# A change to a kernel

A Trainium2 kernel in Tile. Each change is traced through the code before it is run; then its result is given, and at the end why.

## The inputs

From the reference program:

~~~python
D_MODEL = 1024
BATCH = 1
SEQ = 1024
DEPTH = 1
GRID_W = 64
CTX_LEN = 256
EPS = 1e-6
SSD_HEADS = 16
SSD_HEAD_DIM = 64
SSD_INNER = SSD_HEADS * SSD_HEAD_DIM
SSD_GROUPS = 2
SSD_HPG = SSD_HEADS // SSD_GROUPS
SSD_STATE = 128
SSD_CONV = 3
SSD_CHUNK = 128
BC_WIDTH = SSD_GROUPS * SSD_STATE
XBC_WIDTH = SSD_INNER + 2 * BC_WIDTH
DA_HEADS = 4
DA_QK_DIM = 64
DA_V_DIM = 2 * DA_QK_DIM
DA_INNER = DA_HEADS * DA_V_DIM
Q_BLOCK = 128
ROPE_BASE = 10000.0
ROPE_AXIS_DIM = DA_QK_DIM // 2
MIX_WIDTH = SSD_INNER + DA_INNER
SPLITS = (SSD_INNER,
          SSD_INNER + XBC_WIDTH,
          SSD_INNER + XBC_WIDTH + 2 * SSD_HEADS,
          SSD_INNER + XBC_WIDTH + 2 * SSD_HEADS + DA_INNER,
          SSD_INNER + XBC_WIDTH + 2 * SSD_HEADS + 2 * DA_INNER)
IN_WIDTH = SPLITS[-1] + DA_INNER
D_FF = 2816
FFN_CONV = 3
kernel_name = 'hybrid_ssd_diffattn_dit_block'
F32 = jnp.float32
_first_inputs = setup_inputs
~~~

The reference program's inputs, by name, type and shape:

~~~text
x: float32 [1, 1024, 1024]
c: float32 [1, 1024]
ctx: float32 [1, 256, 1024]
c_ctx: float32 [1024]
w_mod: float32 [1, 1024, 6144]
b_mod: float32 [1, 6144]
norm1_g: float32 [1, 1024]
w_in: float32 [1, 1024, 4128]
conv_w: float32 [1, 3, 1536]
conv_b: float32 [1, 1536]
a_log: float32 [1, 2, 16]
dt_bias: float32 [1, 2, 16]
d_skip: float32 [1, 2, 16]
ssd_norm_g: float32 [1, 1024]
lam_q1: float32 [1, 64]
lam_k1: float32 [1, 64]
lam_q2: float32 [1, 64]
lam_k2: float32 [1, 64]
subln_g: float32 [1, 128]
w_out: float32 [1, 1536, 1024]
norm2_g: float32 [1, 1024]
w_up: float32 [1, 1024, 5632]
ffn_conv_w: float32 [1, 3, 2816]
ffn_conv_b: float32 [1, 2816]
w_down: float32 [1, 2816, 1024]
final_g: float32 [1024]
~~~

## The kernel

This version passes the check below. Parts that the changes do not touch are left out, as marked.

~~~python
import math
from contextlib import ExitStack
import numpy as np
import concourse.bass as bass
import concourse.tile as tile
from concourse import mybir
F32 = mybir.dt.float32
F32R = mybir.dt.float32r
AF = mybir.ActivationFunctionType
ALU = mybir.AluOpType
AX = mybir.AxisListType
PSUM = bass.MemoryType.PSUM
DRAM = bass.MemoryType.DRAM
P = 128
D = 1024
KT = D // P
SEQ = 1024
CTX = 256
TOK = SEQ + CTX
NT = TOK // P
CT = CTX // P
NL = SEQ // P
NH = 16
HD = 64
INNER = 1024
NG = 2
NS = 128
DA_H = 4
QK = 64
VD = 128
FF = 2816
NJ = FF // P
EPS = 1e-6
LAM_INIT = 0.8 - 0.6 * math.exp(-0.3 * 0)
GRID_W = 64
A_FILL = 0.9
ENG_B = "ppppdp"
ENG_R = "pdppdp"
LAG = 1
O_LO = "vvvv"
DG_ACT = (0, 1)
V_FIRST = 0
WM_AHEAD = 4
DEC_ACT = ()
TOK_LAG = 2
PP_BUFS = 2
VPS = 4
M_RATE = 1, 1, 1
WM_BUFS = 4
N_PRE = 4
LATE0 = 4
LATE_N = 8
F32_FROM = 2
WT_ENG = "aad"
AHEAD = 1
G_BUFS = 3
HB_BUFS = 2
Z_BUFS = 2
T_BUFS = 2
S_COST = 3.4
M_COST = 1.2
G_LONG = 3.3
G_A = 1.1
G_B = 2.3
N_EARLY = 2
E_B22 = "gvvv"
E_S1 = "vvvv"
E_T1 = "vvvv"
E_S3 = "vgvv"
E_S2 = "vvvv"
E_T2 = "vvvv"
E_T3 = "vvvv"
E_S4 = "gvvv"
E_T4 = "vgvv"
# ... lines 75 to 81 stand in the diff
D_LO = dict(B11="v", B12="v", B21="v", B22="v", T1="v", T2="v", T3="v", T4="v")
D_W = "ggggggg"
D_S = "gggg"
U_BUFS = 2
Y_STEP0 = 3
B_FILL = 1.1
U_X, U_B, U_C, U_Z, U_Q, U_K = 0, 8, 10, 12, 20, 24
def r32(ap):
    return ap.bitcast(F32)
class Prog:
    def __init__(self, tc, io, dbg=None):
        self.tc, self.nc, self.io, self.dbg = tc, tc.nc, io, dbg or {}
        self.pin = False
    def pool(self, es, name, bufs=1, side="left", space=None):
        kw = dict(name=name, bufs=bufs, reuse_waits="tile")
        if space is not None:
            kw["space"] = space
        if space is None:
            kw["side"] = side
        if space is DRAM:
            kw.pop("reuse_waits")
        return es.enter_context(self.tc.tile_pool(**kw))
    def stat_pool(self, es, name, bufs):
        p = self.pool(es, name, bufs, space=PSUM)
        return lambda n: p.tile([P, 512], F32, tag="st", name=n)
    def split(self, hi, lo, src, lo_eng=None):
        nc = self.nc
        nc.scalar.copy(hi, src)
        (lo_eng or nc.vector).tensor_tensor(out=lo, in0=src, in1=hi, op=ALU.subtract)
    def load_w(self, src, kt=KT, w=P, gain=None):
        nc, wp = self.nc, self.wp
        raw = wp.tile([P, kt, w], F32, tag="raw", bufs=self.w_raw, name="w_raw")
        hi = wp.tile([P, kt, w], F32R, tag="hi", bufs=self.w_split, name="w_hi")
        lo = wp.tile([P, kt, w], F32R, tag="lo", bufs=self.w_split, name="w_lo")
        nc.sync.dma_start(raw, src)
        if gain is not None:
            nc.gpsimd.tensor_tensor(out=raw, in0=raw, in1=gain.unsqueeze(2).broadcast_to([P, kt, w]), op=ALU.mult)
        self.split(hi, lo, raw, nc.gpsimd)
        return hi, lo
    def pe(self, ins):
        if self.pin:
            self.tc.keep_in_program_order(ins)
        return ins
    def mm(self, out, lhsT, rhs, start=True, stop=True):
        self.pe(self.nc.tensor.matmul(out, lhsT=lhsT, rhs=rhs, start=start, stop=stop))
    def mm3(self, out, lhs, rhs, first, last):
        self.mm(out, lhs[0], rhs[0], first, False)
        self.mm(out, lhs[1], rhs[0], False, False)
        self.mm(out, lhs[0], rhs[1], False, last)
    def dense(self, out, w, xhi, xlo, t0, n):
        kt = w[0].shape[1]
        for k in range(kt):
            self.mm3(out, (w[0][:, k, :], w[1][:, k, :]),
                     (xhi[:, k, t0:t0 + n], xlo[:, k, t0:t0 + n]), k == 0, k == kt - 1)
    def col_sums(self, sp, pp, src):
        *_, part = self.col_sum_steps(sp, pp, src, len(src))
        return part
    def col_sum_steps(self, sp, pp, src, n):
        nc = self.nc
        for i, s in enumerate(src):
            m = s.shape[-1]
            sq = sp.tile([P, 512], F32, name="sq", bufs=self.sq_bufs)
            nc.scalar.activation(sq[:, :m], s, AF.Square)
            yield
            if i == 0:
                ps = pp("cs_ps")
            j = i % 4
            self.pe(nc.tensor.matmul(ps[32 * j:32 * j + 32, :m], lhsT=self.ones[:, :32], rhs=sq[:, :m], start=i < 4,
                                     stop=i >= n - 4, tile_position=(0, 32 * j)))
        part = sp.tile([P, 512], F32, name="part", bufs=1)
        nc.scalar.copy(part[:, :m], ps[:, :m])
        yield part[:, :m]
    def col_rstd(self, sp, pp, part, n_feat, s0=None):
        nc = self.nc
        nb = part.shape[-1] // P
        ps = pp("cr_ps")
        rhs = self.inv32[:, 0:2] if s0 is None else self.gsel
        w = 2 if s0 is None else 4
        for b in range(nb):
            self.mm(ps[:, b * w:b * w + w], part[:, b * P:(b + 1) * P], rhs)
# ... lines 162 to 182 left out
        ps = pp("bc_ps")
        ps = ps[:, :nb * P]
        self.mm(ps, self.ones, dg[:, :nb, :].rearrange("p b t -> p (b t)"))
        return ps
    def rstd_steps(self, sp, pp, src, n, n_feat, out=None):
        for part in self.col_sum_steps(sp, pp, src, n):
            yield
        rs = self.col_rstd(sp, pp, part, n_feat)
# ... lines 191 to 200 left out
    def token_rstd(self, sp, pp, src, n_feat):
        *_, out = self.rstd_steps(sp, pp, src, len(src), n_feat)
        return out
    def build(self):
        with ExitStack() as es:
# ... lines 206 to 223 left out
            def ssd_rest():
                self.rest = True
                for _ in sd:
# ... lines 227 to 230 left out
    def run(self, at, filler, fill, drain):
        debt = 0.0
        for tile_no, gap in at:
            debt += fill * gap
            while debt > 0:
                cost = next(filler, None)
# ... lines 237 to 241 left out
    def consts(self, es):
# ... lines 243 to 248 left out
        def ld(name, shape, src=None, eng=None):
            t = cp.tile(shape, F32, name="c_" + name)
            (eng or nc.gpsimd).dma_start(t, io[name] if src is None else src)
# ... lines 252 to 255 left out
        self.masks = ld("masks", [P, 3, P], eng=nc.scalar)
# ... lines 257 to 271 left out
        self.gf = ld("gf", [P, KT])
# ... lines 273 to 319 left out
    def late_loads(self):
# ... lines 321 to 330 left out
        for i, n in enumerate(("lq1", "lk1", "lq2", "lk2")):
            nc.sync.dma_start(lamv[:, i, :], io[n].broadcast_to([P, QK]))
    def startup(self, es):
# ... lines 334 to 350 left out
        def load_x(t):
            for k in range(0, KT, 4):
                sl = (slice(None), slice(k, k + 4), slice(t * 512, (t + 1) * 512))
                nc.sync.dma_start(xl[sl], io["xT"][sl])
        parts = ((1, xc, hc, 0, CTX), (0, xl, hl, 0, 512), (0, xl, hl, 512, 512))
        srcs = [[x[:, k, t0:t0 + n] for k in range(KT)] for v, x, h, t0, n in parts]
        load_x(0)
        pms = []
        def mod_mm(g, k0, k1):
            if k0 == 0:
                pms.append(pp.tile([P, 256], F32, tag="m", name="pm"))
# ... lines 362 to 370 left out
        def mod(g):
# ... lines 372 to 376 left out
            for v in range(2):
# ... lines 378 to 383 left out
                ks = slice(4 * g, 4 * g + 4)
                nc.vector.scalar_tensor_tensor(out=self.amod[:, v, ks], in0=self.modc[:, v, 8 + 4 * g:12 + 4 * g],
                                               scalar=1.0, in1=self.g1[:, ks], op0=ALU.add, op1=ALU.mult)
        def scaled(i, rs):
            for k, xs in enumerate(srcs[i]):
                (nc.gpsimd if k % 3 == 2 else nc.vector).tensor_tensor(out=xs, in0=xs, in1=rs, op=ALU.mult)
        def modulated(g, i):
            v, x, (hi, lo), t0, n = parts[i]
            for k in range(4 * g, 4 * g + 4):
# ... lines 393 to 395 left out
                self.split(hi[:, k, t0:t0 + n], lo[:, k, t0:t0 + n], xa, nc.gpsimd if k % 2 else nc.vector)
# ... lines 397 to 434 left out
    def load_v(self, half):
        nc = self.nc
        raw = self.vwp.tile([P, KT, 272], F32, name="vraw", bufs=1)
        w = [self.vwp.tile([P, KT, 272], F32R, name=f"vw{i}", bufs=2) for i in range(2)]
        nc.sync.dma_start(raw, self.io["wV"][half])
        for k in range(0, KT, 4):
            self.split(w[0][:, k:k + 4, :], w[1][:, k:k + 4, :], raw[:, k:k + 4, :], nc.gpsimd)
        self.vws.append(w)
# ... lines 443 to 470 left out
    def inproj(self, es, e_wp):
# ... lines 472 to 474 left out
        with ExitStack() as e, ExitStack() as e_mp:
            mod_i = iter(range(32))
            def mods(n):
                for _, c in zip(range(n), mod_i):
# ... lines 479 to 491 left out
            with ExitStack() as e2:
# ... lines 493 to 495 left out
                for n, (half, i) in enumerate(order):
                    if n == 2 * n_early:
                        for _ in self.late:
# ... lines 499 to 510 left out
                    if LATE0 <= n < 2 * n_early:
                        for _ in range(LATE_N):
                            next(self.late, None)
# ... lines 514 to 517 left out
                    else:
                        self.split(*vst, pv[:, :256])
                    nc.vector.tensor_copy(dtt[:, half, i, :], pv[:, 256:272])
                    for s, v in enumerate(vst):
# ... lines 522 to 530 left out
            with ExitStack() as e2:
# ... lines 532 to 534 left out
                for pair in range(2):
                    for u0, ctx, dst in ((U_K, True, self.kd), (U_Q, False, self.qd)):
                        (ca, la), (cb, lb) = unit(u0 + 2 * pair, ctx), unit(u0 + 2 * pair + 1, ctx)
                        def put(ab, r, t0, n):
                            hi = rp.tile([P, 512], F32R, name="rhi", bufs=3)
                            lo = rp.tile([P, 512], F32R, name="rlo", bufs=3)
                            if ctx:
                                self.split(hi[:, :n], lo[:, :n], r)
# ... lines 543 to 546 left out
                            for s, t in ((0, hi), (1, lo)):
                                nc.sync.dma_start(r32(dst[pair, :, s, ab, :, t0:t0 + n]), r32(t[:, :n]))
# ... lines 549 to 552 left out
                        for t in range(2):
                            sl = slice(t * 512, (t + 1) * 512)
# ... lines 555 to 562 left out
                        if pair == 0 and ctx:
                            self.dt_prep(pp)
                        else:
                            for _ in range(4):
                                self.decay_prep(gp, *next(prep))
            for a in prep:
                self.decay_prep(gp, *a)
            with ExitStack() as e2:
# ... lines 571 to 585 left out
                for u in range(12):
# ... lines 587 to 591 left out
                    if ctx:
                        late.append((u, y))
# ... lines 594 to 663 left out
    def zproj(self, es):
        nc = self.nc
        zp = self.pool(es, "zp", 2, side="right")
        for u in range(KT):
            w = self.load_w(self.io["wU"][U_Z + u])
            for t in range(2):
                p = self.pm.tile([P, 512], F32, tag="mm", name="pz")
                sl = slice(t * 512, (t + 1) * 512)
# ... lines 672 to 681 left out
    def attention(self, es):
# ... lines 683 to 685 left out
        def load_head(h):
            pair, hh = divmod(h, 2)
            S, K = [], []
            for c in range(2):
                hc = 2 * hh + c
                s = ap.tile([P, SEQ], F32R, name="S")
                nc.sync.dma_start(r32(s), r32(self.qd[pair, hc].rearrange("a b r t -> (a b r) t")))
                k2 = []
                for part in range(2):
                    kt = ap.tile([P, TOK], F32R, name=f"K{part}")
                    for dup in range(2):
                        nc.sync.dma_start(r32(kt[dup * 64:(dup + 1) * 64, :]),
                                          r32(self.kd[pair, hc, part].rearrange("b r t -> (b r) t")))
                    k2.append(kt)
                S.append(s), K.append(k2)
            v = []
            for s in range(1 if h >= F32_FROM else 2):
                vt = ap.tile([P, NT, VD], F32R, name=f"V{s}")
                nc.sync.dma_start(r32(vt), r32(self.vd[h, s]))
                v.append(vt)
            return S, K, v
        def scores(n, c, st):
            h, qt = divmod(n, NL)
            S, K, _ = heads[h]
# ... lines 710 to 714 left out
            acc = self.s0[:, qt, h:h + 1] if c == 0 else st[:, 4:5]
            nc.vector.tensor_reduce(out=st[:, c:c + 1], in_=sc, axis=AX.X, op=ALU.max, negate=True)
            nc.scalar.activation(et, sc, AF.Exp, bias=st[:, c:c + 1], accum_out=acc)
# ... lines 718 to 725 left out
        def transpose(n, w, wt, gi):
# ... lines 727 to 735 left out
            else:
                self.split(hi, lo, tr[:, :m, :])
# ... lines 738 to 752 left out
        wt, done, prev = None, None, None
        for n in range(n_all + 2):
# ... lines 755 to 761 left out
            if done is not None:
                values(*done)
                done = None
# ... lines 765 to 773 left out
            if prev is not None:
                if m % 2 == 0:
                    wt = [[ap.tile([P, 4, 256], F32R, name=f"wt{s}", bufs=4) for s in range(2)] for _ in range(3)]
# ... lines 777 to 780 left out
                if m % 2 == 1:
                    done = (m, wt)
                yield n, G_A if long else G_B
            prev = (n, st, [e0, e1]) if n < n_all else None
    def ssd(self, es):
# ... lines 786 to 801 left out
        def state(d, i, prev, xw, bt):
# ... lines 803 to 805 left out
            for g in range(NG):
                sl = slice(g * 512, (g + 1) * 512)
# ... lines 808 to 831 left out
        def main(c, g):
            i, cs, ks = c + CT, slice(c * P, (c + 1) * P), slice(4 * g, 4 * g + 4)
# ... lines 834 to 848 left out
            def go():
                xg = slice(g * 512, (g + 1) * 512)
# ... lines 851 to 862 left out
                for d, st in ((0, self.Hf), (1, hb)):
# ... lines 864 to 871 left out
                    ts.append(t)
# ... lines 873 to 883 left out
                late.append((yg, zc, ks, cs, e[5]))
                yield M_COST * 0.85
                if len(late) > LAG:
                    yield from finish()
            return go
        def finish():
            yg, zc, ks, cs, e = late.pop(0)
            pt = self.pm.tile([P, 4, P], F32, tag="mm", name="yt")
            for q in range(4):
                self.pe(nc.tensor.transpose(pt[:, q, :], yg[:, q * P:(q + 1) * P], self.ident))
            if e is nc.gpsimd:
                y = sp.tile([P, 4, P], F32, name="yt")
                nc.scalar.copy(y, pt)
            else:
                y = pt
            e.tensor_tensor(out=zc, in0=y, in1=zc, op=ALU.mult)
            nc.sync.dma_start(self.yd[ks, :, cs].rearrange("k p t -> p k t"), zc)
            yield M_COST * 0.43
# ... lines 902 to 904 left out
        for c in range(NL):
            units += [(main, (c, 0)), (main, (c, 1))]
            if c < NL - 1:
                units.append((fwd, (c + CT, c)))
        ready = []
        for n in range(len(units) + AHEAD):
            if n < len(units):
# ... lines 912 to 914 left out
                ready.append(f(*a))
            if n >= AHEAD:
                yield from ready.pop(0)()
        while late:
            yield from finish()
    def mixffn(self, es, ssd_rest, e_pm):
        nc, io = self.nc, self.io
        sls = [slice(t * 512, (t + 1) * 512) for t in range(2)]
        e_o, e_p2, e_x1, e_mx, e_ysl, e_ysr, e_ffn, e_ep, e_tp1 = (ExitStack() for _ in range(9))
# ... lines 924 to 935 left out
        for t in range(2):
            yo = [yop.tile([P, DA_H, 512], F32R, name=f"yo{i}") for i in range(2)]
            rc = self.col_rstd(op, p2, self.col_sums(op, p2, os[t]), VD, self.s0[:, 4 * t:4 * t + 4, :])
            for h, o in enumerate(os[t]):
# ... lines 940 to 942 left out
                self.split(yo[0][:, h, :], yo[1][:, h, :], o, nc.gpsimd if O_LO[h] == "g" else None)
            yos.append(yo)
# ... lines 945 to 958 left out
        def step(gen, n=1):
            r = None
            for _ in range(n):
                r = next(gen, r)
            return r
# ... lines 964 to 968 left out
        for dt in range(KT):
            wa = self.load_w(io["wO"][dt][:, 8:12, :], kt=4)
            nc.sync.dma_start(x1[:, dt, :], io["xT"][:, dt, :])
            for t in range(2):
# ... lines 973 to 976 left out
                if 2 * dt + t >= Y_STEP0:
                    y0 = step(yp) or y0
        *_, y0 = [y0] + list(yp)
# ... lines 980 to 983 left out
        st = bank = lambda name: pu.tile([P, 512], F32, tag="b", name=name)
        tpool = [self.pool(es, "tp0", 4)]
        wp = self.pool(es, "wu")
        def operand(t):
            return [tpool[t].tile([P, 4, 512], F32R, tag="T", name=f"T{i}") for i in range(2)]
        def raw_w(src):
            raw = wp.tile([P, KT, P], F32, name="wraw", bufs=4)
            raw = raw[:, :src.shape[1], :]
            nc.sync.dma_start(raw, src)
            return raw
        def parts(src, lo_eng=None):
            kt = src.shape[1]
            hi, lo = (wp.tile([P, 4, P], F32R, name=n, bufs=3)[:, :kt, :] for n in ("whi", "wlo"))
            self.split(hi, lo, src, lo_eng or nc.gpsimd)
            return hi, lo
        def product(out, w, T, first, last):
            kt = w[0].shape[1]
            for k in range(kt):
                self.mm3(out, (w[0][:, k, :], w[1][:, k, :]), (T[0][:, k, :], T[1][:, k, :]),
                         first and k == 0, last and k == kt - 1)
        yp = y_prep(1, self.pool(e_ysl, "ysl"), st)
        def mix(t, ysr, each, half=lambda: None):
            ys, rs = ysr
            for dt in range(KT):
                raw = raw_w(io["wO"][dt][:, 0:8, :])
                p = bank("pb")
                for c in range(2):
                    ks = slice(4 * c, 4 * c + 4)
                    product(p, parts(raw[:, ks, :]), [y[:, ks, :] for y in ys], c == 0, c == 1)
# ... lines 1013 to 1024 left out
        def split_t(T, k, src, eng):
            self.split(T[0][:, k, :], T[1][:, k, :], src, eng)
# ... lines 1027 to 1029 left out
        got = {}
        def each0(dt):
            step(n2[0])
        def half0():
            got["y"] = step(yp) or got.get("y")
        def each1(dt):
            step(n2[1])
            if dt > 2:
                return
            rs = step(n2[0])
            if dt == 2:
                for T, k0 in ((B11, 0), (B21, 4)):
                    for k in range(4):
                        norm2(0, k0 + k, rs)
                        split_t(T, k, x1[:, k0 + k, sls[0]], nc.gpsimd if k % 2 else nc.vector)
        mix(0, y0, each0, half0)
        B11, B21 = operand(0), operand(0)
        mix(1, got["y"], each1)
        class Unit:
            def __init__(u, i0, n=2):
                u.i0, u.A, u.early = i0, [], False
                u.load(n)
            def load(u, n):
                u.A += [raw_w(io["wUp"][u.i0 + len(u.A) + i]) for i in range(n)]
            def sub(u, i, half):
                return u.A[i][:, 4 * half:4 * half + 4, :]
# ... lines 1056 to 1059 left out
            def mul(u, src, T, eng=None):
                ps = bank("pu")
                product(ps, parts(src, eng), T, True, True)
                return ps
            def p1(u, keep=False):
                ps = u.mul(u.sub(0, 0), B11)
                u.X = ep.tile([P, 512], F32, name="X1", bufs=N_EARLY) if keep else wp.tile([P, 512], F32, name="X", bufs=2)
                nc.scalar.copy(u.X, ps)
            def p2(u, keep=False):
                u.P2 = u.mul(u.sub(0, 1), B21)
# ... lines 1070 to 1076 left out
            def p356(u, which):
                we = lambda i: {"v": nc.vector, "g": nc.gpsimd}[E_W[i]] if u in first else None
                if which == 3:
                    u.S1 = u.sums(u.sub(1, 0), u.sub(1, 1), ALU.add)
                    u.S2 = u.sums(u.S1, u.sub(0, 0), ALU.subtract)
                    u.P3 = u.mul(u.sums(u.sub(0, 1), u.S2, ALU.subtract), B22, we(0))
# ... lines 1083 to 1117 left out
        step(n2[1])
        first[0].p2()
        step(n2[1])
        first[1].p1()
        rs = step(n2[1])
# ... lines 1123 to 1125 left out
        for u in early:
            u.p1(True)
            u.p2(True)
            u.A = []
# ... lines 1130 to 1133 left out
        tpool.append(self.pool(e_tp1, "tp1", 10))
        T1, T2, T3, B22, T4 = (operand(1) for _ in range(5))
        b11, b12, b21, b22 = ([x1[:, k0 + k, sls[t]] for k in range(4)] for k0, t in ((0, 0), (0, 1), (4, 0), (4, 1)))
        def sub(out, a, b, e):
            eng[e].tensor_tensor(out=out, in0=a, in1=b, op=ALU.subtract)
        eng = {"v": nc.vector, "g": nc.gpsimd}
        for k in range(4):
            norm2(1, 4 + k, rs)
            split_t(B22, k, b22[k], eng[E_B22[k]])
        for u in first:
            u.p356(3)
        for k in range(4):
            norm2(1, k, rs)
            sub(b11[k], b12[k], b11[k], E_S1[k])
            split_t(T1, k, b11[k], eng[E_T1[k]])
        for u in first:
            u.p356(5)
        for k in range(4):
            sub(b12[k], b22[k], b12[k], E_S3[k])
            sub(b22[k], b22[k], b11[k], E_S2[k])
            split_t(T2, k, b22[k], eng[E_T2[k]])
        for u in first:
            u.p356(6)
        for k in range(4):
            split_t(T3, k, b12[k], eng[E_T3[k]])
            sub(b21[k], b21[k], b22[k], E_S4[k])
            split_t(T4, k, b21[k], eng[E_T4[k]])
# ... lines 1161 to 1163 left out
        for j in range(0, NJ, 2):
            gate, val = first if j == 0 else (early + [Unit(i0) for i0 in (NJ + 2, 2)[N_EARLY:]]) if j == 2 else (Unit(NJ + j), Unit(j))
            for u in (gate, val):
                u.load(2 - len(u.A))
# ... lines 1168 to 1184 left out
        self.down(es, tpool, wp, bank, raw_w, parts, product)
    def gated(self, gp, p, b11, b12, b21, b22):
        nc = self.nc
        T = gp.tile([P, 4, 512], F32, tag="gt", name="T")
        for i, (a, b) in enumerate(((b12, b11), (b22, T[:, 0, :]), (b22, b12), (b21, T[:, 1, :]))):
            {"v": nc.vector, "g": nc.gpsimd}[U_T[i]].tensor_tensor(out=T[:, i, :], in0=a, in1=b, op=ALU.subtract)
        for i, b in enumerate((b11, b12, b21, b22)):
            if i != 1 or p >= NJ // 2 - D_BLOCKS[-1]:
                nc.sync.dma_start(self.gf_d[p, i], b)
        nc.sync.dma_start(self.gf_d[p, 4:8].rearrange("t p f -> p t f"), T)
    def down(self, es, tpool, wp, bank, raw_w, parts, product):
        nc, io = self.nc, self.io
        sls = [slice(t * 512, (t + 1) * 512) for t in range(2)]
        cuts = slice(0, 256), slice(256, 512)
        eng = {"v": nc.vector, "g": nc.gpsimd}
        xp = self.pool(es, "xp", 8, side="right")
        td = self.pool(es, "td", 14)
        class Tmp:
            def tile(_, shape, dt, name, bufs=None):
                if shape[-1] < P:
                    return small.tile(shape, dt, name=name, bufs=2)
                return wp.tile(shape, dt, tag="S", name=name, bufs=S_BUFS)
        small = self.pool(es, "sml")
        fp = Tmp()
        x = [[None] * 4 for t in range(2)]
        def load_x(u):
            for t in range(2):
                x[t][u] = xp.tile([P, 2, 512], F32, name="xf")
                nc.sync.dma_start(x[t][u], self.x1d[2 * u:2 * u + 2].rearrange("k p t -> p k t")[:, :, sls[t]])
        class Block:
            def __init__(u, k0, n):
                u.k0, u.n, u.raw, u.T = k0, n, {}, {}
            def stage(u, name):
                r = u.raw[name] = tpool[0].tile([P, 4, 512], F32, tag="T", name="stg")[:, :u.n, :]
                o = ("B11", "B12", "B21", "B22", "T1", "T2", "T3", "T4").index(name)
                p = u.k0 // 2
                nc.sync.dma_start(r, self.gf_d[p:p + u.n, o].rearrange("k p f -> p k f"))
            def make(u, name):
                T = u.T[name] = [td.tile([P, 3, 512], F32R, tag="T", name=f"T{i}")[:, :u.n, :] for i in range(2)]
                r = u.raw.pop(name)
                for i in range(0, u.n, D_CH):
                    c = slice(i, min(i + D_CH, u.n))
                    self.split(T[0][:, c, :], T[1][:, c, :], r[:, c, :], eng[D_LO[name]])
        def sums(in0, in1, op, e):
            n = in0.shape[1]
            t = wp.tile([P, 4, P], F32, tag="S", name="S", bufs=S_BUFS)[:, :n, :]
            eng[e].tensor_tensor(out=t, in0=in0, in1=in1, op=op)
            return t
        def acc(dt, t, ps, c=slice(0, 512)):
            o = x[t][dt // 2][:, dt % 2, c]
            nc.vector.scalar_tensor_tensor(out=o, in0=ps, scalar=self.gate5[:, dt:dt + 1], in1=o, op0=ALU.mult, op1=ALU.add)
        def weights(blk, u):
            return [raw_w(io["wD"][2 * u + i][:, blk.k0:blk.k0 + 2 * blk.n, :]) for i in range(2)]
        def unit(blk, u, A):
            a11, a12, a21, a22 = (A[i][:, h::2, :] for i in range(2) for h in range(2))
            T, d0, d1 = blk.T, 2 * u, 2 * u + 1
            def mul(w, e, name):
                ps = bank("pd")
                product(ps, parts(w, eng[e]), T[name], True, True)
                return ps
            p = mul(a11, D_W[0], "B11")
            X = wp.tile([P, 512], F32, name="X", bufs=2)
            nc.scalar.copy(X, p)
            acc(d0, 0, p)
            yield
            acc(d0, 0, mul(a12, D_W[1], "B21"))
            s1 = sums(a21, a22, ALU.add, D_S[0])
            yield
            p = mul(s1, D_W[2], "T1")
            acc(d0, 1, p)
            acc(d1, 1, p)
            s2 = sums(s1, a11, ALU.subtract, D_S[1])
            yield
            p = mul(s2, D_W[3], "T2")
            u2 = add("U2", p, X)
            acc(d0, 1, u2)
            s4 = sums(a12, s2, ALU.subtract, D_S[2])
            yield
            acc(d0, 1, mul(s4, D_W[4], "B22"))
            s3 = sums(a11, a21, ALU.subtract, D_S[3])
            yield
            u3 = add("U3", mul(s3, D_W[5], "T3"), u2)
            acc(d1, 1, u3)
            acc(d1, 0, u3)
            yield
            acc(d1, 0, mul(a22, D_W[6], "T4"))
            yield
        def add(name, ps, sb):
            o = small.tile([P, 512], F32, name=name)
            nc.vector.tensor_tensor(out=o, in0=ps, in1=sb, op=ALU.add)
            return o
# ... lines 1276 to 1298 stand in the diff
            k0 += 2 * n
        stages = [(b, n) for b in blocks for n in ORDER] + [(blocks[-1], "B12")]
        makes = list(stages)
        def make():
            b, n = makes.pop(0)
            b.make(n)
            if stages:
                b, n = stages.pop(0)
                b.stage(n)
        for _ in range(4):
            b, n = stages.pop(0)
            b.stage(n)
            if not stages or len(makes) - len(stages) == 1:
                A = weights(blocks[0], 0)
                load_x(0)
        for _ in range(7 - D_LAG):
            make()
        due = []
# ... lines 1317 to 1371 stand in the diff
    k = w.shape[0] // P
    return w.reshape(k, P, w.shape[1])[:, :, cols].transpose(1, 0, 2)
def _rope_tables():
    inv = np.power(np.float32(10000.0), -np.arange(0, 32, 2, dtype=np.float32) / np.float32(32)).astype(np.float32)
    row = np.repeat(np.arange(SEQ // GRID_W), GRID_W).astype(np.float32)
    col = np.tile(np.arange(GRID_W), SEQ // GRID_W).astype(np.float32)
    ang = np.concatenate([(row[:, None] * inv).T, (col[:, None] * inv).T])
    ang = np.tile(ang, (4, 1))
    return np.ascontiguousarray(np.stack([np.cos(ang), np.sin(ang)], axis=1).astype(np.float32))
def layouts(i):
    g = lambda n: np.asarray(i[n])
    w_in = g("w_in")[0]
    cols = []
    for base, n in ((1024, 8), (2048, 2), (2304, 2), (0, 8)):
        for u in range(n):
            cols.append(base + u * P + np.arange(P))
    for base in (2592, 3104):
        for pair in range(2):
            for half in range(2):
                c = [base + (2 * pair + hh) * 128 + m * 64 + ax * 32 + half * 16 + np.arange(16)
                     for hh in range(2) for m in range(2) for ax in range(2)]
                cols.append(np.concatenate(c))
    a = {}
    a["wU"] = np.stack([_units(w_in, c) for c in cols])
    a["wV"] = np.stack([_units(w_in, np.concatenate([3616 + 256 * h + np.arange(256), 2560 + 16 * h + np.arange(16)]))
                        for h in range(2)])
    w_mod = g("w_mod")[0]
    a["wmA"] = w_mod[:, :2048].reshape(KT, P, 2, 2, 512).transpose(3, 0, 1, 2, 4).reshape(2, KT, P, D)
    a["wmB"] = w_mod[:, 2048:].T.reshape(32, P, D)
    w_out = g("w_out")[0]
    a["wO"] = np.stack([_units(w_out, d * P + np.arange(P)) for d in range(KT)])
    w_up = g("w_up")[0]
    a["wUp"] = np.stack([_units(w_up, d * P + np.arange(P)) for d in range(2 * NJ)])
    w_down = g("w_down")[0]
    a["wD"] = np.stack([_units(w_down, d * P + np.arange(P)) for d in range(KT)])
    a["xT"] = g("x")[0].T.reshape(KT, P, SEQ).transpose(1, 0, 2)
    a["ctxT"] = g("ctx")[0].T.reshape(KT, P, CTX).transpose(1, 0, 2)
    a["c_col"] = _col(g("c")[0], KT)
    a["cctx_col"] = _col(g("c_ctx"), KT)
    a["c_row"] = g("c")
    a["bmod"] = _col(g("b_mod")[0], 48)
    a["g1"], a["g2"], a["gf"] = _col(g("norm1_g")[0], KT), _col(g("norm2_g")[0], KT), _col(g("final_g"), KT)
    a["gs"] = _col(g("ssd_norm_g")[0], KT)
    a["subg"] = _col(g("subln_g")[0], 1)
    a["convw"] = g("conv_w")[0].reshape(3, 12, P).transpose(2, 0, 1)
    a["convb"] = _col(g("conv_b")[0], 12)
    a["fcw"] = g("ffn_conv_w")[0].reshape(3, NJ, P).transpose(2, 0, 1)
    a["fcb"] = _col(g("ffn_conv_b")[0], NJ)
    a["alog"] = g("a_log")[0].reshape(1, 32)
    a["dtb"] = g("dt_bias")[0].reshape(1, 32)
    a["dskp"] = g("d_skip")[0][None]
    for n, s in (("lq1", "lam_q1"), ("lk1", "lam_k1"), ("lq2", "lam_q2"), ("lk2", "lam_k2")):
        a[n] = g(s)
    s = np.arange(P)
    a["masks"] = np.stack([np.eye(P), s[:, None] <= s[None, :], s[:, None] >= s[None, :]], axis=1).astype(np.float32)
    a["rope"] = _rope_tables()
    return {k: np.ascontiguousarray(v) for k, v in a.items()}
def kernel(**inputs):
    import concourse.bacc as bacc
    from concourse.bass_utils import run_bass_kernel_spmd
    arrays = layouts(inputs)
    nc = bacc.Bacc("TRN2", target_bir_lowering=False, num_devices=1)
    io = {n: nc.dram_tensor(n, a.shape, mybir.dt.from_np(a.dtype), kind="ExternalInput").ap() for n, a in arrays.items()}
    io["outT"] = nc.dram_tensor("outT", (KT, P, SEQ), F32, kind="ExternalOutput").ap()
    with tile.TileContext(nc, schedule_with_timeline_sim=True) as tc:
        Prog(tc, io).build()
    r = run_bass_kernel_spmd(nc, [arrays], core_ids=[0])
    out = np.asarray(r.results[0]["outT"]).reshape(D, SEQ)
    return np.ascontiguousarray(out.T).reshape(1, SEQ, D)
~~~

## The check

Each version is built for the chip and then run in the instruction-level simulator with its race detector on. The run must end, and the outputs must be finite and agree with the reference within bounds. A version can fail by a data race, a semaphore race, a deadlock, NaN or inf, wrong values, a read of memory that it has not written, or a refusal by the build. The simulator fills memory that was never written with NaN and refuses most reads of bytes that still belong to an earlier tile. Tile gives a tile its slot at its first write; tiles of one tag take their slots in the order in which the code first writes them, while other ready work may be reordered; a deadlock over slots is found when the kernel is built. The race detector takes semaphore waits and drains, with what follows from them, as order. Queue order serves between TensorE's matmuls and transposes, except in the row-tile case below; on another engine it does not order a compute instruction's write after an earlier compute instruction's read, whatever the distance. It also counts as data races, when nothing orders them, two engines on one PSUM bank and 32-partition quadrant, reads included; two matmuls from different row tiles of one tiling mode into one bank and quadrant; and two Pool instructions in which different Q7 cores both read or both write the same 16 partitions, the cores being counted from each operand's start partition. A wait on an engine's compute instruction covers its earlier compute instructions. Most reads of SBUF or PSUM bytes last written under another tensor's name are refused, padding included.

## Change 1, to the kernel above

~~~diff
--- before.py
+++ after.py
@@ -75,7 +75,10 @@
 E_W = "ggv"
 FIRST_GAP = 12.0
 S_BUFS = 6
-D_BLOCKS = 3, 3, 3, 2
+D_BLOCKS = 3, 3, 2, 3
+D_PLAIN = 2
+D_WP = "gv"
+FIN = "vvvvvvvv", "aaaaaaaa", "vvvvvvvv"
 D_LAG = 2
 D_CH = 1
 U_T = "vvvv"
@@ -1276,23 +1279,30 @@
         ORDER = "B11", "B21", "T1", "T2", "B22", "T3", "T4"
         xs = [], [], []
         rsd = [self.rstd_steps(fp, bank, iter(v), KT, D, o) for v, o in zip(xs, (None, None, False))]
-        got = [None] * 3
-        def step(i, n=1):
-            for _ in range(n):
-                got[i] = next(rsd[i], got[i])
-        def finish(i):
-            t, c = ((0, slice(0, 512)), (1, cuts[0]), (1, cuts[1]))[i]
+        got, done = [None] * 3, [0] * 3
+        part = [(0, slice(0, 512)), (1, cuts[0]), (1, cuts[1])]
+        def step(j):
+            if done[j] < min(len(xs[j]), KT) or len(xs[j]) == KT and done[j] < KT + 3:
+                got[j] = next(rsd[j], got[j])
+                done[j] += 1
+                if done[j] == KT + 3:
+                    finish(j)
+        def finish(j):
+            t, c = part[j]
             for k in range(KT):
                 o = x[t][k // 2][:, k % 2, c]
-                if i == 1:
+                if FIN[j][k] == "a":
                     nc.scalar.mul(o, o, self.gf[:, k:k + 1])
-                    nc.gpsimd.tensor_tensor(out=o, in0=o, in1=got[i], op=ALU.mult)
+                    nc.gpsimd.tensor_tensor(out=o, in0=o, in1=got[j], op=ALU.mult)
                 else:
-                    nc.vector.scalar_tensor_tensor(out=o, in0=o, scalar=self.gf[:, k:k + 1], in1=got[i],
+                    nc.vector.scalar_tensor_tensor(out=o, in0=o, scalar=self.gf[:, k:k + 1], in1=got[j],
                                                    op0=ALU.mult, op1=ALU.mult)
                 if k % 2:
                     dst = io["outT"][k - 1:k + 1].rearrange("k p t -> p k t")
                     nc.sync.dma_start(dst[:, :, sls[t]][:, :, c], x[t][k // 2][:, :, c])
+        def ready(dt, j):
+            t, c = part[j]
+            xs[j].append(x[t][dt // 2][:, dt % 2, c])
         blocks, k0 = [], 0
         for n in D_BLOCKS:
             blocks.append(Block(k0, n))
@@ -1317,55 +1327,42 @@
         seq = [(b, u) for b in range(len(blocks)) for u in range(4)]
         for n, (b, u) in enumerate(seq):
             blk, final = blocks[b], b == len(blocks) - 1
-            if final and u == 3:
+            if final and u == 4 - D_PLAIN:
                 break
             nxt = weights(blocks[seq[n + 1][0]], seq[n + 1][1]) if n + 1 < len(seq) else None
             if b == 0 and u < 3:
                 load_x(u + 1)
             for i, _ in enumerate(unit(blk, u, A)):
-                if b == 0 and u == 0 and i < D_LAG:
+                if (b == 0 and u == 0 and i < D_LAG or u == 3 and i >= D_LAG or b and u == 0 and i < D_LAG or
+                        final and u == 3 - D_PLAIN and i == 2 + D_LAG):
                     make()
-                if u == 3 and i >= D_LAG or b and u == 0 and i < D_LAG or final and u == 2 and i == 2 + D_LAG:
-                    make()
-                if final and u and i in (2, 4):
+                if final and u and i in (1, 2, 4, 5):
                     for j in range(3):
                         step(j)
             if final:
-                for k in (2 * u, 2 * u + 1):
-                    for t, c, v in ((0, slice(0, 512), xs[0]), (1, cuts[0], xs[1]), (1, cuts[1], xs[2])):
-                        v.append(x[t][u][:, k % 2, c])
+                for j in range(3):
+                    ready(2 * u, j), ready(2 * u + 1, j)
             A = nxt
-        T = blk.T
-        w = [parts(a, eng[D_W[0]]) for a in A]
-        pair = lambda name, c: [t[:, :, c] for t in T[name]]
-        full = slice(0, 512)
-        def plain(i, t, c, between=lambda: None):
-            ps = bank("pd")[:, c]
-            for h, names in enumerate((("B11", "B12"), ("B21", "B22"))):
-                product(ps, [v[:, h::2, :] for v in w[i]], pair(names[t], c), h == 0, h == 1)
-                between()
-            acc(6 + i, t, ps, c)
-        xq = lambda i, t, c: x[t][3][:, i, c]
-        plain(0, 0, full, lambda: [step(j) for j in range(3)])
-        xs[0].append(xq(0, 0, full))
-        plain(1, 0, full)
-        step(0)
-        xs[0].append(xq(1, 0, full))
-        plain(0, 1, full, lambda: step(0))
-        for v, c in zip(xs[1:], cuts):
-            v.append(xq(0, 1, c))
-        step(1), step(2)
-        plain(1, 1, cuts[0], lambda: step(0))
-        step(0)
-        finish(0)
-        xs[1].append(xq(1, 1, cuts[0]))
-        step(1)
-        plain(1, 1, cuts[1], lambda: step(1))
-        step(1)
-        finish(1)
-        xs[2].append(xq(1, 1, cuts[1]))
-        step(2, 5)
-        finish(2)
+        raws = A + [a for v in range(u + 1, 4) for a in weights(blk, v)]
+        ws = {}
+        for j, (t, c) in enumerate(part):
+            for i, raw in enumerate(raws):
+                dt = 2 * u + i
+                ps = bank("pd")[:, c]
+                if j == 0:
+                    both = tpool[0].tile([P, 2, 2 * blk.n, P], F32R, tag="T", name="T")
+                    w = [both[:, s] for s in range(2)]
+                    self.split(*w, raw, eng[D_WP[i % 2]])
+                    ws[i] = w
+                for h, names in enumerate((("B11", "B12"), ("B21", "B22"))):
+                    product(ps, [v[:, h::2, :] for v in ws[i]], [v[:, :, c] for v in blk.T[names[t]]], h == 0, h == 1)
+                    for q in range(j + 1):
+                        step(q)
+                acc(dt, t, ps, c)
+                ready(dt, j)
+        while done[0] < KT + 3 or done[1] < KT + 3 or done[2] < KT + 3:
+            for j in range(3):
+                step(j)
 def _col(a, n):
     return np.ascontiguousarray(np.asarray(a).reshape(n, P).T)
 def _units(w, cols):
~~~

### Trace

**Step 1. Hunks in order.**
- Constants: `D_BLOCKS` goes from 3,3,3,2 to 3,3,2,3. `D_PLAIN`, `D_WP` and `FIN` are new.
- `step`/`finish`: `step(j)` now carries a guard and a counter `done[j]`, and calls `finish` itself. `finish` picks engines by `FIN`. `ready` appends to `xs`.
- Unit loop: it breaks at `u == 2` of the last block. `make` conditions are merged, and steps run at i in (1, 2, 4, 5).
- Tail: four raw weight tiles, four split tiles in `tpool[0]` tag "T", three parts of direct products into `bank("pd")`, and a closing while loop.

**Step 2. Do the new block sizes cover the data?** k0 runs 0, 6, 12, 16 and ends at 22 = NJ. The row pairs p start at 0, 3, 6, 8. The last block stages "B12" from `gf_d[8:11, 1]`. `gated` writes index 1 when `p >= NJ // 2 - D_BLOCKS[-1]`, which is p >= 8. All three rows have a writer, so the read is of written memory.

**Step 3. Make count.** `stages` has 4·7 + 1 = 29 entries. Five makes come before the loop (`7 - D_LAG`). `unit` yields seven times, i = 0..6. Block 0, u 0 gives 2. `u == 3 and i >= 2` gives 5 for each of blocks 0, 1, 2, so 15. `b and u == 0 and i < 2` gives 2 for each of blocks 1, 2, 3, so 6. `final and u == 1 and i == 4` gives 1. The total is 29, so `makes.pop(0)` never meets an empty list and `T["B12"]` exists before the tail.

**Step 4. Where does B12 find slots in `td`?** There are 14 slots, and the last block's seven operands hold all of them. B12 is made after yield 4 of u = 1, the last unit. T1 was last read before yield 2 and T2 before yield 3, and the tail reads neither. Four slots are therefore free by earlier program work. The old code had the same relation at its last unit, u = 2.

**Step 5. `tpool[0]`, four slots of 4·512·4 = 8192 bytes.** `both` is [P, 2, 6, P] at 4 bytes, which is 6144 bytes, so the slot size does not grow. Four `both` tiles live to the end of j = 2. Do any stage tiles still hold a slot? All 29 were popped and split by step 3, the last at u = 1, i = 4, before the first `both` is written. Four live tiles in four slots fit, with no fifth request.

**Step 6. Raw weights, four slots.** At the break, `A` is `weights(blk, 2)` loaded during u = 1. `weights(blk, 3)` takes the two slots of u = 1's own weights, whose last readers (`a22` for T4) precede it. `src.shape[1]` is 6, within KT = 8. `raws` is wD 4, 5, 6, 7, matching `dt = 2 * u + i` with u = 2.

**Step 7. The split and product.** `self.split(*w, raw, ...)` writes `both[:, 0]` on ScalarE and `both[:, 1]` on gpsimd or vector. All operands are in SBUF, so the Pool engine touches no PSUM. `v[:, h::2, :]` has three chunks and `blk.T` tiles have n = 3. For t = 0 the pairs are B11, B21 and for t = 1 they are B12, B22, as in the removed `plain`. Comprehension variables do not leak. `start` is true only at h = 0, k = 0. The steps between h = 0 and h = 1 write other tiles of tag "b", each a full bank, so their `first_mm` clears nothing in the `pd` bank; the Trainium skill (PSUM) limits that clear to the output's own bank and quadrants.

**Step 8. Can the list iterator run dry early?** A `next` past the current end of `xs[j]` would end the sum for good. The guard is `done[j] < min(len(xs[j]), KT)`: the call with done = d fetches element d and needs len > d. Trips: u = 1 has len 2, so the four rounds give done = 2. After u = 1 the length is 4. In j = 0, dt 4 brings done[0] to 4 and len to 5; dt 5 gives 5 and 6; dt 6 gives 6 and 7; dt 7 gives 7 and 8. In j = 1, dt 4 gives done[0] 8 then 9, dt 5 gives 10 then 11, and `finish(0)` runs. `done[1]` follows the same way and reaches 11 in j = 2, dt 5. `done[2]` ends j = 2 at 7 with len 8, and the while loop carries it to 11.

**Step 9. Is yield 11 the value?** Lines 191 to 200 are left out. Yet `n2[1]` is stepped eight times in `mix`, then three more, and `rs` is taken from the eleventh; that local `step` returns None on exhaustion. The old `rsd[1]` also got exactly 11 nexts before `finish(1)`. For `rsd[2]`, with `False`, the old code used 12. Does it need the twelfth? The old `rsd[0]` also got 12 although its twin needed 11, so the count is slack there. The branch for `False` is unseen; gpsimd is kept away from `got[2]` by FIN[2] = "v", as before. A residual doubt stays here.

**Step 10. `finish` placement.** `finish(0)` runs when eight `acc` calls on t = 0 are in the program, and every Square read comes before it. `finish(1)` scales columns 0..255 of x[1] while j = 2 accumulates columns 256..511, which are disjoint; Tile tracks the rest. Nothing later reads x[0].

**Step 11. Tag "S", six slots.** In u = 1, s1 plus three `sq` plus s2 make 5 live. Afterwards three pending `sq` plus s2 and s4 make 5, and s3 at most a sixth. In the tail no `sums` run: two pending `sq`, then a part, a diagonal and an rstd make about 5, as in the old tail.

**Step 12. PSUM banks.** The pool size is not printed. The old peak was `pd`, two `cs_ps` and the pair `cr_ps`/`bc_ps` inside `plain(1, 1, cuts[0])`; the new one at j = 1, dt 5 is the same. Three `cs_ps` beside `pd` also occurred before.

**Step 13. Smaller block third.** For n = 2, stage, make, `parts` and `sums` all slice to `:u.n` or kt, so no unwritten third chunk is read.

**Step 14. Weighing.** No certain fault was found. The riskiest new access is the four long-lived `both` tiles in the four slots shared with the stages; it is closed by the make at `final and u == 3 - D_PLAIN and i == 2 + D_LAG`, the 29th. The unseen `False` branch is the remaining risk. The forecast is that the version passes.

Verdict before the run: it passes the check (chance of passing: 88 in 100).

### Result

The version passed the check.

## Why change 1 passed

A near version deadlocked:

~~~text
DeadlockException: Deadlock detected!
Tile T0_14163 (needed by I-14165, InstTensorCopy from kernel.py::112) is waiting for a slot of tag 'T' of pool 'td' (bufs=14); all of that tag's slots are held by T0_13677, T0_13703, T0_13774, T0_14033, T0_14079, T0_14109, T0_14136, T1_13678, T1_13704, T1_13775, T1_14034, T1_14080, T1_14110, T1_14137.
If the tiles on a line above must be live at the same time, raise bufs= for their tag or give some of them another tag.
  line 1432, in kernel: with tile.TileContext(nc, schedule_with_timeline_sim=True) as tc:
~~~

From that version to this one:

~~~diff
--- before.py
+++ after.py
@@ -1351,5 +1351,6 @@
                 ps = bank("pd")[:, c]
                 if j == 0:
-                    w = [td.tile([P, 2 * blk.n, P], F32R, tag="T", name=f"T{i}") for i in range(2)]
+                    both = tpool[0].tile([P, 2, 2 * blk.n, P], F32R, tag="T", name="T")
+                    w = [both[:, s] for s in range(2)]
                     self.split(*w, raw, eng[D_WP[i % 2]])
                     ws[i] = w
~~~

The riskiest place is storage for the plain-product weights. Each of the four raws is split once at `j == 0`, and `ws[i]` keeps it until the third part, so four split pairs are live together.

The tail also needs B11, B21, B22 and B12, which is 8 tiles of `td`. In the near version the weight pairs were tag "T" of `td` too: 8 + 8 = 16 tiles for 14 slots. The message fits. Seven `T0` and seven `T1` tiles hold everything, and `T0_14163` waits. By count and id spacing, `T0_14079`, `T0_14109` and `T0_14136` are likely the first three weights, and `T0_14163` the fourth. The fourth raw's product in part 0 comes before any weight's last read in part 2. That product is also the last reader of B11 and B21, and B12 and B22 are read in the later parts, so no slot can come free.

This version writes `both = tpool[0].tile([P, 2, 2 * blk.n, P], F32R, tag="T", name="T")`. Each raw takes one slot holding both halves, 6144 bytes in a slot of 8192. Four tiles fit the four slots of `pool(es, "tp0", 4)`, because the last stage there is split at `final and u == 3 - D_PLAIN and i == 2 + D_LAG`, before the tail. The deciding rule, that tiles live together need separate slots, comes from the message.

On a chip. No chip run of this version is shown, and a pass in the simulator leaves that open.

The trace in hindsight. The forecast was right. Step 5 decided it: four `both` tiles in the four slots of `tpool[0]`, with no fifth request and the 29th make already done. Step 3 supports it, since 5 + 2 + 15 + 6 + 1 recounts to 29. Step 4 covered B12 in `td`; the weights are absent from `td` now, leaving 8 tiles live there in the tail. Step 10 miscounts: `finish(0)` does not follow eight `acc` calls on t = 0, since each `unit` alone makes four of them and every block adds more. What holds is that the last `acc` on each of the eight row tiles of t = 0 comes before it, so its conclusion stands. Step 9's doubt about the `False` branch rested on left-out lines; the pass settles that 11 calls give a usable `got[2]`. Step 12 compared peaks without the printed pool size, and step 11's tail count was given as "about 5"; the pass shows that the build found no slot cycle in either.

To carry over. When products are reordered so that each split weight is kept across several output parts, count every kept pair together with the operands still live under the same pool tag. Check also that the earlier users of the chosen tag have had their last read before the tail.
